# A change to a kernel

A Trainium2 kernel in raw Bass. Each change is traced through the code before it is run; then its result is given, and at the end why.

## The inputs

From the reference program:

~~~python
D_MODEL = 1024
BATCH = 1
SEQ = 128
DEPTH = 2
DEC_BATCH = 1
DEC_SEQ = 512
PAST_LEN = 128
GRID_W = 64
EPS = 1e-6
N_MOD = 6
SSD_HEADDIM = 64
SSD_HEADS = D_MODEL // SSD_HEADDIM
SSD_INNER = SSD_HEADS * SSD_HEADDIM
SSD_GROUPS = 2
SSD_STATE = 128
SSD_CONV_W = 3
SSD_CHUNK = 128
SSD_XBC = SSD_INNER + 2 * SSD_GROUPS * SSD_STATE
SC_WIDTH = D_MODEL
SC_CONV_W = 3
MIX0_IN = SSD_INNER + SSD_XBC + 2 * SSD_HEADS + 3 * SC_WIDTH
MIX0_OUT = SSD_INNER + SC_WIDTH
NA_HEAD_DIM = 64
NA_HEADS = D_MODEL // NA_HEAD_DIM
NA_INNER = NA_HEADS * NA_HEAD_DIM
NA_KH = 8
NA_KW = 16
Q_BLOCK = 128
D_FF = ((8 * D_MODEL // 3 + 255) // 256) * 256
FFN_CONV_W = 3
N_SSD_LAYERS = (DEPTH + 1) // 2
N_NA_LAYERS = DEPTH // 2
kernel_name = 'hybrid_ssd_conv_natten_prefix_dit_step'
~~~

The reference program's inputs, by name, type and shape:

~~~text
x_prompt: float32 [1, 128, 1024]
x_sample: float32 [1, 512, 1024]
state_ssd: float32 [1, 1, 2, 16, 64, 128]
cache_k: float32 [1, 1, 128, 16, 64]
cache_v: float32 [1, 1, 128, 16, 64]
c: float32 [1, 1024]
c_ctx: float32 [1024]
ada_w: float32 [2, 1024, 6144]
ada_b: float32 [2, 6144]
norm_mix_g: float32 [2, 1024]
norm_ffn_g: float32 [2, 1024]
ssd_w_in: float32 [1, 1024, 5664]
ssd_conv_w: float32 [1, 3, 1536]
ssd_conv_b: float32 [1, 1536]
ssd_dt_bias: float32 [1, 2, 16]
ssd_a_log: float32 [1, 2, 16]
ssd_d: float32 [1, 2, 16]
ssd_norm_g: float32 [1, 1024]
sc_conv_w: float32 [1, 3, 1024]
mix0_w_out: float32 [1, 2048, 1024]
na_w_qkv: float32 [1, 1024, 3072]
na_rpb: float32 [1, 16, 15, 31]
na_w_out: float32 [1, 1024, 1024]
ffn_w_gate: float32 [2, 1024, 2816]
ffn_w_up: float32 [2, 1024, 2816]
ffn_conv_w: float32 [2, 3, 2816]
ffn_w_down: float32 [2, 2816, 1024]
final_norm_g: float32 [1024]
~~~

## The kernel

This version passes the check below. Parts that the changes do not touch are left out, as marked.

~~~python
from contextlib import ExitStack, contextmanager
import concourse.bass as bass
from concourse import mybir
F32 = mybir.dt.float32
F32R = mybir.dt.float32r
I32 = mybir.dt.int32
ALU = mybir.AluOpType
ACT = mybir.ActivationFunctionType
P = 128
D = 1024
C = D // P
NCTX, NLAT = 128, 512
PAD = 4
LAT0 = NCTX + PAD
T = LAT0 + NLAT
HALF = T // 2
NB0 = HALF - LAT0
HEADS, HD, NS = 16, 64, 128
GROUPS = 2
LC = NLAT // P
NC = LC + 1
EPS = 1e-6
GRID_W = 64
ROWS = NLAT // GRID_W
QW, SPAN = 16, 32
# ... lines 26 to 30 left out
FF = 2816
FC = FF // P
FA = 12
FB = FC - FA
KINDS = 5
K_DA, K_SUM, K_DT, K_END, K_DEC = range(KINDS)
RAW, RING = 2, 4
MODS = 6
DEPTH = 2
OUT_ACT, OUT_DVE = (0, 2), (1, 3, 4)
OWN = 3
# ... lines 42 to 47 left out
MIX_SLOTS = 4 * C
OUT_SLOTS = 2 * C
QKV_SLOTS = 3 * C
NA_SLOTS = C
SLOT_IN = 0
SLOT_MIX = SLOT_IN + IN_SLOTS
SLOT_OUT = SLOT_MIX + MIX_SLOTS
FFN_SLOTS = 2 * FC + 2 * 2 * C
SLOT_FFN = [SLOT_OUT + OUT_SLOTS, SLOT_OUT + OUT_SLOTS + FFN_SLOTS + QKV_SLOTS + NA_SLOTS]
SLOT_QKV = SLOT_FFN[0] + FFN_SLOTS
SLOT_NA = SLOT_QKV + QKV_SLOTS
ALL_SLOTS = SLOT_FFN[1] + FFN_SLOTS
TILE_MIX = IN_SLOTS
TILE_OUT = TILE_MIX + MIX_SLOTS
FFN_TILES = 2 * FC + 2 * C
TILE_FFN = [TILE_OUT + C, TILE_OUT + C + FFN_TILES + QKV_SLOTS + C]
TILE_QKV = TILE_FFN[0] + FFN_TILES
TILE_NA = TILE_QKV + QKV_SLOTS
# ... lines 66 to 68 left out
R_C, R_CCTX, R_NMIX, R_NFFN, R_FIN, R_SNORM, R_CW, R_CB = 0, 8, 16, 32, 48, 56, 64, 100
R_ADAB, R_SCW = P, P + 96
R_FW = [2 * P, 3 * P]
XBC = 12
WIN = [32, 24, 8, 0]
# ... lines 74 to 78 left out
    def did(self, ins):
        ins.then_inc(self.sem, 1)
        self.n += 1
    def wait(self):
        self.eng.wait_ge(self.sem, self.base + self.n)
    def then_wait(self, ins):
        self.did(ins)
        self.wait()
    @contextmanager
    def loop(self, count, per):
        start = self.base + self.n
        with self.eng.Fori(0, count) as i:
            self.base, self.n = start + i * per, 0
            yield i
            assert self.n == per, f"steps per iteration: {self.n}"
        self.base, self.n = start + count * per, 0
def trunk(nc, x_prompt, x_sample, state_ssd, cache_k, cache_v, c, c_ctx, ada_w, ada_b, norm_mix_g, norm_ffn_g,
# ... lines 96 to 100 left out
    with ExitStack() as ctx:
# ... lines 102 to 110 left out
        act_hi = sb("act_hi", [P, C * T], F32R)
# ... lines 112 to 123 stand in the diff
        csil_w = sb("csil_w", [P, C, ADA_COLS])
# ... lines 125 to 129 left out
        mod = sb("mod", [P, DEPTH * MODS, C, 2])
        scale_a = sb("scale_a", [P, C, 2])
# ... lines 132 to 135 left out
        def at(name, off, shape, dt=F32):
            n = 4
            for s in shape[1:]:
                n *= s
            assert off + n <= arena_bytes, (name, off + n, arena_bytes)
            return nc.alloc_sbuf_tensor_at(name, shape, dt, offset=at_base + off)
# ... lines 142 to 144 left out
        AFTER = X0 + CT
        ROW = 2592
# ... lines 147 to 155 left out
        rinv = at("rinv", AFTER + ROW, [P, T])
# ... lines 157 to 159 left out
        acc = at("acc", N0, [P, T])
# ... lines 161 to 166 stand in the diff
        first += [nc.alloc_sbuf_tensor_at(f"first{5 + n}", [P, C, 2 * P], F32, offset=first_lo_at + n * 2 * C * P * 4) for n in range(2)]
        xs = at("xs", 0, [P, C * T])
        xs_lo = at("xs_lo", 0, [P, C * T], F32R)
# ... lines 170 to 204 left out
        fg = [at("fg0", FA * T * 4, [P, T + 2]), at("fg1", FA * T * 4 + ROW, [P, T + 2])]
        ft = [at("ft0", FA * T * 4 + 2 * ROW, [P, T]), at("ft1", FA * T * 4 + 3 * ROW, [P, T])]
        fe = [at("fe0", FA * T * 4 + 4 * ROW, [P, T]), at("fe1", FA * T * 4 + 5 * ROW, [P, T])]
        fa = [at("fa0", FA * T * 4 + 6 * ROW, [P, T]), at("fa1", AFTER + FA * T * 4, [P, T])]
        TQ = NLAT + NCTX
        kt = at("kt", 0, [P, C * TQ])
        qt = at("qt", C * TQ * 4, [P, C * TQ])
        vwin = at("vwin", 2 * C * TQ * 4, [P, 8 * P])
# ... lines 213 to 222 left out
        bias = na("bias", [P, 2, 3, 384])
        vs = na("vs", [P, TQ])
# ... lines 225 to 238 left out
        ps = ctx.enter_context(nc.psum_tensor("ps", [P, 8, 512], F32))
        S = {n: sem(n) for n in (
# ... lines 241 to 245 left out
            "squares_ready squares_used squares_summed roots_ready token_inverse rinv_spread scaled_ready rinv_ready pool_scaled act_high "
            "act_ready x_spilled x_reloaded wdt_loaded wdt_ready dt_summed sc_ready sums_ready group_summed "
# ... lines 248 to 254 stand in the diff
        V = lambda s: ps[:, 2 * s:2 * s + 2, 0:HALF]
# ... lines 256 to 262 stand in the diff
        def rows(dram, k0, k1, col):
            return dram.rearrange("(k p) n -> p k n", p=P)[:, k0:k1, bass.ds(col, P)]
# ... lines 265 to 268 left out
        def _(sp):
# ... lines 270 to 380 left out
            for s in range(2):
                sp.wait_ge(S[f"tile_free{s}"], TILE_QKV // 2)
            sp.dma_start(x_dram, x[:]).then_inc(S["x_spilled"], 16)
            def windows_of(h):
                return [bass.AP(tensor=tab_dram.tensor, offset=h * (DR * TABW) + r * TABW, ap=[[1, QW], [TABW, ROWS], [1, 48]])
                        for r in range(ROWS)]
            def window_load(hh, windows):
# ... lines 388 to 393 stand in the diff
            sp.dma_start(vc[:], cache_v[0, 0].rearrange("s h d -> s (h d)")).then_inc(S["caches_loaded"], 16)
# ... lines 395 to 419 left out
        def _(pool):
# ... lines 421 to 439 left out
            def norm(n):
                pool.wait_ge(S["rinv_ready"], n + 1)
                for q in range(C - OWN):
                    g.tensor_tensor(nx[:, q], x[:, (OWN + q) * T:(OWN + q + 1) * T], rinv[:], ALU.mult).then_inc(S["pool_scaled"], 1)
# ... lines 444 to 447 left out
                low(SLOT_IN, 0, s)
# ... lines 449 to 459 stand in the diff
            pool.wait_ge(S["x_spilled"], 32)
# ... lines 461 to 463 left out
            with pool.Fori(0, C) as i:
                for hh in range(2):
                    pool.wait_ge(S[f"win_loaded{hh}"], 128 * i + 128)
                    pool.wait_ge(S["bias_used"], 2 * i + hh + 1)
                    for t in range(3):
                        dst = bias[:, hh, t, 0:256].rearrange("p (k r c) -> p k r c", k=2, r=ROWS)
                        w = win[:, hh, :, TSTART[t]:TSTART[t] + SPAN].rearrange("p r (k c) -> p k r c", k=2)
                        m = masks[:, t, :].rearrange("p (k c) -> p k c", k=2).unsqueeze(2).broadcast_to([P, 2, ROWS, QW])
                        last = g.tensor_tensor(dst, w, m, ALU.add)
                    last.then_inc(S["bias_ready"], 1)
# ... lines 474 to 480 stand in the diff
        def chunk_of(buf, k, cols=slice(0, T)):
            return buf[:, k * T + cols.start:k * T + cols.stop]
# ... lines 483 to 489 stand in the diff
                    hi, lo = w_hi[:, s, k * P:k * P + P], w_lo[:, s, k * P:k * P + P]
                    start, stop = first and k == ks[0], last and k == ks[-1]
                    for h in range(2):
                        cols = slice(h * HALF, h * HALF + HALF)
                        out = ps[:, 2 * tset + h, 0:HALF]
                        t.matmul(out, hi, chunk_of(src_hi, k0 + k, cols), start=start, stop=False)
                        t.matmul(out, hi, chunk_of(src_lo, k0 + k, cols), start=False, stop=False)
# ... lines 497 to 502 stand in the diff
            def tile_free(tb, per, i, k):
# ... lines 504 to 514 stand in the diff
                    pe.wait_ge(S["mod_ready"], 1 + C)
                pe.wait_ge(S["squares_used"], C * (n + 1))
                token_sums(bank, P).then_inc(S["squares_summed"], 1)
# ... lines 518 to 522 left out
            def norm_spread(n):
                bank = 2 if n == 0 else 6
                pe.wait_ge(S["token_inverse"], n + 1)
                t.matmul(ps[:, bank + 1, 0:P], rinv_t[:, LC, 0:1].broadcast_to([P, P]), ident[:], start=True, stop=True
                         ).then_inc(S["rinv_spread"], 1)
# ... lines 528 to 535 stand in the diff
                    for b in range(2):
# ... lines 537 to 719 left out
            with pe.Fori(0, 2) as i:
                for q in range(ADA_STEPS):
                    pair, n = q // 2, q % 2
                    slot = SLOT_OUT + 4 * pair
                    if n == 0:
                        for k in range(2):
                            pe.wait_ge(S["low_split"], slot + k + 1 + 8 * i)
                            tile_free(TILE_OUT + 2 * pair, 4, i, k)
# ... lines 728 to 745 stand in the diff
# ... lines 746 to 766 left out
            def turn_out(i, k):
# ... lines 768 to 770 left out
# ... lines 771 to 781 stand in the diff
                bank = 4 + 2 * (s % 2)
# ... lines 783 to 794 stand in the diff
# ... lines 795 to 800 left out
            for s in range(2):
                pe.wait_ge(S[f"tile_free{s}"], TILE_NA // 2)
# ... lines 803 to 866 left out
# ... lines 867 to 875 stand in the diff
            token_sums(0, 0).then_inc(S["token_sums"], 1)
        @block.scalar
        def _(act):
            a = nc.scalar.activation
            st = Steps(act, S["act"])
            def split(b, i, s):
                act.wait_ge(S[f"raw_loaded{s % RAW}"], slot16(b, i, s))
                if not (isinstance(i, int) and b + s + 4 * i < RING):
                    act.wait_ge(S["slot_used"], b + s - RING + 1 + 4 * i)
                a(w_hi[:, s], raw[:, s % RAW], ACT.Copy).then_inc(S["high_split"], 1)
            def used(b, i, s):
                act.wait_ge(S["slot_used"], b + s + 1 + 4 * i)
            def square(n, src, c):
                if not (n == 0 and isinstance(c, int) and c == 0):
                    act.wait_ge(S["squares_used"], C * n + c)
                a(sq[:], src[:, bass.ds(c * T, T)], ACT.Square).then_inc(S["squares_ready"], 1)
            def root(n):
                bank = 3 if n == 0 else 7
                a(eps[:, 1:2], eps[:, 0:1], ACT.Sqrt)
                act.wait_ge(S["squares_summed"], n + 1)
                a(root_t.rearrange("p n q -> p (n q)"), ps[:, bank, P:P + 2 * NC], ACT.Sqrt, scale=1.0 / D, bias=eps[:, 0:1]
# ... lines 897 to 906 stand in the diff
                scaled(n, c)
                for lo, hi, stream in STREAMS:
                    ins = a(act_hi[:, bass.ds(c * T + lo, hi - lo)], nt[:, s, lo:hi], ACT.Identity,
                            bias=mod[:].rearrange("p m c s -> p (m c s)")[:, bass.ds((shift * C + c) * 2 + stream, 1)])
                ins.then_inc(S["act_high"], 1)
            def normed_all(n, shift):
                with act.Fori(0, OWN // 2) as i:
                    for s in range(2):
                        normed(n, 2 * i + s, s, shift)
                normed(n, OWN - 1, (OWN - 1) % 2, shift)
                for q in range(C - OWN):
                    c0 = OWN + q
                    act.wait_ge(S["pool_scaled"], (C - OWN) * (n - (n > 0)) + q + 1)
                    for lo, hi, stream in STREAMS:
                        ins = a(nx[:, q, lo:hi], nx[:, q, lo:hi], ACT.Identity, scale=scale_a[:, c0, stream:stream + 1],
# ... lines 922 to 931 stand in the diff
                a(arow[:], ps[:, bank, :], ACT.Copy).then_inc(S["row_copied"], 1)
            act.wait_ge(S["par_ready"], 1)
            a(csth[:].rearrange("p s k -> p (s k)"), par[:, R_C:R_C + 2 * C], ACT.Tanh, scale=0.5).then_inc(S["csil_tanh"], 1)
# ... lines 935 to 999 left out
                    a(F(cgs[:]), V(1), ACT.Copy).then_inc(S["tile_free1"], 1)
# ... lines 1001 to 1004 left out
                    act.wait_ge(S["tile_free0"], (TILE_MIX + 4 * j0) // 2 + 2 + 2 * i)
# ... lines 1006 to 1017 left out
            act.wait_ge(S["tile_free1"], TILE_OUT // 2)
# ... lines 1019 to 1028 left out
            def only_splits(b, count):
                with act.Fori(0, count) as i:
                    for s in range(4):
                        split(b + 4, i, s)
            def tiles_added(n, b, tb, last_slot, splits):
                def turn(i, splits):
                    for s in range(4):
                        if splits:
                            split(b + 4, i, s)
# ... lines 1038 to 1043 stand in the diff
                                a(gx[:, k], x[:, bass.ds((2 * i + k) * T, T)], ACT.Copy, scale=par[:, bass.ds(R_FIN + k + 2 * i, 1)]
                                  ).then_inc(S["gx_ready"], 1)
# ... lines 1046 to 1051 left out
            def out_turn(i, pair):
                b = SLOT_OUT + 4 + 4 * pair
                for s in range(2):
                    split(b, 2 * i, s)
# ... lines 1056 to 1064 stand in the diff
            def ffn(lay):
                b, tb = SLOT_FFN[lay], TILE_FFN[lay]
                f = lay * FC
# ... lines 1068 to 1081 stand in the diff
                    tb += 2 * nf
                    if f0 == 0:
                        only_splits(b, C // 2)
# ... lines 1085 to 1093 stand in the diff
                for h in range(2):
                    ins = a(vtok[:, 4 * h:4 * h + 4, bass.ds((4 * i + s) * P, P)],
                            ps[:, 4 + 2 * (s % 2) + h, :].rearrange("p (w n) -> p w n", w=4), ACT.Copy)
                ins.then_inc(S["v_taken"], 1)
            with act.Fori(0, 2) as i:
                for s in range(4):
                    split(SLOT_QKV + 4, i, s)
# ... lines 1101 to 1117 stand in the diff
                act.wait_ge(S["scores_taken"], 10 * i + u + 3)
# ... lines 1119 to 1153 left out
            act.dma_start(new_k[0, 0].rearrange("s h d -> s (h d)"), kc[:]).then_inc(S["k_stored"], 16)
# ... lines 1155 to 1164 stand in the diff
            a(root_t.rearrange("p n q -> p (n q)"), ps[:, 0, 0:2 * NC], ACT.Sqrt, scale=1.0 / D, bias=eps[:, 0:1]
              ).then_inc(S["token_roots"], 1)
            act.wait_ge(S["token_roots"], 2)
            for n in OUT_ACT:
                st.then_wait(a(outs[:, n, :], outs[:, n, :], ACT.Copy, scale=rinv_t[:, n, 0:1]))
# ... lines 1170 to 1172 left out
        def _(dve):
# ... lines 1174 to 1176 left out
            def used(b, i, s):
                dve.wait_ge(S["slot_used"], b + s + 1 + 4 * i)
            def bcast(ap, axis, shape):
                return ap.unsqueeze(axis).broadcast_to(shape)
# ... lines 1181 to 1197 left out
            def add_squares(n, c0):
                dve.wait_ge(S["squares_ready"], C * n + c0 + 1)
                if not (n == 0 and isinstance(c0, int) and c0 == 0):
                    dve.wait_ge(S["squares_used"], C * n + c0)
                tt(acc[:], acc[:], sq[:], ALU.add).then_inc(S["squares_used"], 1)
# ... lines 1203 to 1215 left out
            st.then_wait(ts(qf[:, 3:4], qf[:, 0:1], float(QW // 2), None, ALU.min))
            kcf, dist, ok = (qf[:, 4 + n * SPAN:4 + (n + 1) * SPAN] for n in range(3))
            for n, last_col in enumerate((31.0, 31.0, 23.0)):
                st.then_wait(ts(dist, kcf, qf[:, 1 + n:2 + n], -1.0, ALU.add, ALU.mult))
                st.then_wait(ts(dist, dist, last_col, None, ALU.add))
                st.then_wait(ts(ok, dist, 0.0, None, ALU.is_ge))
                st.then_wait(stt(masks[:, n, :], dist, float(QW - 1), ok, ALU.is_le, ALU.mult))
# ... lines 1223 to 1230 stand in the diff
            st.then_wait(tt(mod[:, 0:2].rearrange("p m c s -> p (m c) s"), ps[:, 5, 0:4 * C].rearrange("p (m s) -> p m s", s=2),
# ... lines 1232 to 1236 left out
            ins.then_inc(S["mod_ready"], 1)
            def norm_times(src, c0, s, gain):
                if gain is None:
                    for lo, hi, stream in STREAMS:
                        ins = stt(nt[:, s, lo:hi], src[:, bass.ds(c0 * T + lo, hi - lo)],
                                  scale_a[:].rearrange("p c s -> p (c s)")[:, bass.ds(2 * c0 + stream, 1)], rinv[:, lo:hi], ALU.mult, ALU.mult)
# ... lines 1243 to 1248 stand in the diff
                    for dst in (act_hi, act_lo):
                        st.did(v.tensor_copy(dst[:].rearrange("p (c t) -> p c t", c=C)[:, :, NCTX:LAT0],
                                             zeros[:].rearrange("p (c t) -> p c t", c=C)))
                if n > 1:
                    inverse(n)
                else:
                    st.wait()
# ... lines 1256 to 1429 left out
                    stt(F(zs[:]), F(zs[:]), 1.0, V(0), ALU.add, ALU.mult).then_inc(S["tile_free0"], 1)
# ... lines 1431 to 1445 left out
                    dve.wait_ge(S["tile_free1"], tb // 2 + 1 + 2 * i)
                    tt(F(gpad[:, 1:T + 1]), V(0), F(cgs[:]), ALU.mult).then_inc(S["tile_free0"], 1)
# ... lines 1448 to 1460 left out
                    tt(F(yb[:, bass.ds(j * T, T)]), V(1), F(cgs[:]), ALU.mult).then_inc(S["tile_free1"], 1)
# ... lines 1462 to 1472 left out
            def residual(slots, k, m, sec, n=None):
                dve.wait_ge(S["slot_used"], slots)
                for bank, lo, hi, col0, stream in PIECES:
                    dst = x[:, bass.ds(m * T + col0, hi - lo)]
                    gate = mod[:].rearrange("p m c s -> p (m c s)")[:, bass.ds(2 * (sec * C + m) + stream, 1)]
                    ins = stt(dst, ps[:, 2 * k + bank, lo:hi], gate, dst, ALU.mult, ALU.add)
                ins.then_inc(S[f"tile_free{k}"], 1)
# ... lines 1480 to 1514 stand in the diff
                                down(i, m)
# ... lines 1516 to 1524 left out
                    b, tb = b + 2 * C, tb + C
            def copy_out(i, k):
                m = 2 * i + k
# ... lines 1528 to 1558 stand in the diff
            dve.sem_inc(S["scores_taken"], 2)
            dve.sem_inc(S["pt_ready"], 2)
            dve.sem_inc(S["o_ready"], 2)
# ... lines 1562 to 1567 stand in the diff
            def queries(i, h):
# ... lines 1569 to 1571 left out
                v.tensor_copy(qz[hp, h, NLAT:TQ], qt[hp, bass.ds(i * TQ + NLAT, NCTX)]).then_inc(S["q_taken"], 1)
# ... lines 1573 to 1624 left out
            outputs_low(C - 1)
# ... lines 1626 to 1636 stand in the diff
            v.reciprocal(rinv_t, root_t).then_inc(S["token_roots"], 1)
            dve.wait_ge(S["token_roots"], 2)
            for n in OUT_DVE:
                ts(outs[:, n, :], outs[:, n, :], rinv_t[:, n, 0:1], None, ALU.mult).then_inc(S["out_scaled"], 1)
# ... lines 1641 to 1659 left out
~~~

## The check

Each version is built for the chip and then run in the instruction-level simulator with its race detector on. The run must end, and the outputs must be finite and agree with the reference within bounds. A version can fail by a data race, a semaphore race, a deadlock, NaN or inf, wrong values, a read of memory that it has not written, or a refusal by the build. The simulator fills memory that was never written with NaN and refuses most reads of bytes that still belong to an earlier tile.

## Change 1, to the kernel above

~~~diff
--- before.py
+++ after.py
@@ -112,12 +112,17 @@
         outs_at = -(-nc.sbuf_base // 32) * 32
         act_lo = sb("act_lo", [P, C * T], F32R)
         assert nc.sbuf_base == outs_at + C * T * 4, (nc.sbuf_base, outs_at)
+        act_both = nc.alloc_sbuf_tensor_at("act_both", [P, 2, C, T], F32R, offset=outs_at - C * T * 4)
         ident = sb("ident", [P, P])
         ones = sb("ones", [P, P])
         eps = sb("eps", [P, 2])
         zeros = sb("zeros", [P, C * PAD])
         tri_at = -(-nc.sbuf_base // 32) * 32
         tri = sb("tri", [P, 4, P])
+        pads = nc.alloc_sbuf_tensor_at("pads", [P, 2, C, PAD], F32R, offset=tri_at)
+        wsum = nc.alloc_sbuf_tensor_at("wsum", [P, FC], F32, offset=tri_at + 256)
+        gb = nc.alloc_sbuf_tensor_at("gb", [P, 2, 2], F32, offset=tri_at + 352)
+        wb = nc.alloc_sbuf_tensor_at("wb", [P, 2, 2], F32, offset=tri_at + 384)
         par = sb("par", [P, 4 * P])
         halfw = sb("halfw", [P, 48])
         csil = sb("csil", [P, C, 2])
@@ -161,6 +166,7 @@
         sq = at("sq", N0 + ROW, [P, T])
         arow = at("arow", N0 + ROW, [P, ADA_N])
         frow = at("frow", 0, [2, 2 * D])
+        spread = at("spread", 118752, [P, T])
         first_at = [2 * CT, AFTER + 4 * ROW, AFTER + 4 * ROW + 8192, AFTER + 4 * ROW + 16384,
                     (arena_bytes - 2 * D * 4) // 32 * 32]
         first = [at(f"first{n}", o, [P, C, 2 * P]) for n, o in enumerate(first_at)]
@@ -248,7 +254,7 @@
             "group_ready prep_ready xtok_ready xtok_taken ctok_ready ctok_taken rows_ready rows_exp seg_ready "
             "seg_exp m_ready hf_ready hf_taken hb_ready hb_taken y_ready cstate_ready cstate_taken cstate_stored "
             "h0_loaded gate_tanh csil_tanh sums_exp dt_exp a_exp wdt_high yb_high xin_ready conv_scaled conv_ready "
-            "conv_tanh ffn_conv ffn_gelu ffn_ready ffn_high yb_ready q_taken v_windowed v_transposed v_taken "
+            "conv_tanh scale_ready act_free ffn_mid ffn_up ffn_conv ffn_gelu ffn_ready ffn_high yb_ready q_taken v_windowed v_transposed v_taken "
             "caches_loaded kc_transposed kc_ready attn_copied scores_ready scores_taken probs_ready pt_ready "
             "pt_copied o_ready o_taken o_transposed o_high o_low win_loaded0 win_loaded1 bias_ready bias_used "
             "gx_ready gx_turned out_copied token_sums token_roots out_scaled stored k_stored dve act pool").split()}
@@ -256,7 +262,9 @@
         F = lambda a: a.rearrange("p (b n) -> p b n", b=2)
         PIECES = [(0, 0, NCTX, 0, 1), (0, LAT0, HALF, LAT0, 0), (1, 0, HALF, HALF, 0)]
         STREAMS = [(0, NCTX, 1), (LAT0, T, 0)]
-        SCALED = [0, OWN, OWN + C, 2 * OWN + C, 3 * OWN + C]
+        HALVES = [(0, NCTX + PAD // 2), (NCTX + PAD // 2, T)]
+        SCALED = [0, OWN]
+        DEFERRED = {2: (3, 4, R_NFFN), 3: (MODS, MODS + 1, R_NMIX + C), 4: (MODS + 3, MODS + 4, R_NFFN + C)}
         block = ctx.enter_context(nc.Block())
         def slot16(b, i, s):
             return 16 * ((b + s) // RAW + 1) + 16 * (4 // RAW) * i
@@ -388,6 +396,7 @@
                 for r in range(ROWS):
                     sp.dma_start(win[QW * r:QW * r + QW, hh], windows[r]).then_inc(S[f"win_loaded{hh}"], 16)
             sp.wait_ge(S["act_ready"], 4 * C)
+            sp.wait_ge(S["squares_summed"], 4)
             sp.wait_ge(S["x_spilled"], 32)
             sp.wait_ge(S["table_stored"], 16)
             sp.dma_start(kc[:], cache_k[0, 0].rearrange("s h d -> s (h d)")).then_inc(S["caches_loaded"], 16)
@@ -449,11 +458,9 @@
             with pool.Fori(0, SLOT_FFN[0] // 4) as i:
                 for s in range(4):
                     low(SLOT_IN + 4, i, s)
-            norm(2)
             with pool.Fori(0, (SLOT_QKV - SLOT_FFN[0]) // 4) as i:
                 for s in range(4):
                     low(SLOT_FFN[0] + 4, i, s)
-            norm(3)
             with pool.Fori(0, (SLOT_NA - SLOT_QKV) // 4 - 1) as i:
                 for s in range(4):
                     low(SLOT_QKV + 4, i, s)
@@ -474,7 +481,6 @@
             with pool.Fori(0, NA_SLOTS // 4) as i:
                 for s in range(4):
                     low(SLOT_NA + 4, i, s)
-            norm(4)
             with pool.Fori(0, (ALL_SLOTS - SLOT_FFN[1]) // 4 - 1) as i:
                 for s in range(4):
                     low(SLOT_FFN[1] + 4, i, s)
@@ -483,7 +489,7 @@
         @block.tensor
         def _(pe):
             t = nc.tensor
-            def half_slot(tset, s, ks, src_hi, src_lo, first, last, k0=0, before=None):
+            def half_slot(tset, s, ks, src_hi, src_lo, first, last, k0=0, before=None, frees=False):
                 for k in ks:
                     if before is not None:
                         pe.wait_ge(S[before[0]], before[1] + k)
@@ -497,6 +503,8 @@
                     for h in range(2):
                         cols = slice(h * HALF, h * HALF + HALF)
                         mm = t.matmul(ps[:, 2 * tset + h, 0:HALF], lo, chunk_of(src_hi, k0 + k, cols), start=False, stop=stop)
+                    if frees and not stop:
+                        mm.then_inc(S["act_free"], 1)
                 return mm
             def slot_ready(b, i, s):
                 pe.wait_ge(S["low_split"], b + s + 1 + 4 * i)
@@ -504,11 +512,17 @@
                 n = tb + k
                 if not (isinstance(i, int) and n + per * i < 2):
                     pe.wait_ge(S[f"tile_free{k % 2}"], n // 2 + (per // 2) * i)
-            def whole_tile(b, i, s, tb, per, k, norm=None):
+            def whole_tile(b, i, s, tb, per, k, norm=None, frees=False, between=None):
                 slot_ready(b, i, s)
                 tile_free(tb, per, i, k)
-                before = ("act_ready", C * norm + 1) if norm is not None and s == 0 else None
-                half_slot(k % 2, s, range(C), act_hi, act_lo, True, True, before=before).then_inc(S["slot_used"], 1)
+                before = ("act_ready", C * norm + 1) if norm is not None else None
+                if between is None:
+                    mm = half_slot(k % 2, s, range(C), act_hi, act_lo, True, True, before=before, frees=frees)
+                else:
+                    half_slot(k % 2, s, range(C // 2), act_hi, act_lo, True, False, before=before)
+                    between()
+                    mm = half_slot(k % 2, s, range(C // 2, C), act_hi, act_lo, False, True, before=before)
+                mm.then_inc(S["slot_used"], 1)
             def norm_stats(n):
                 bank = 3 if n == 0 else 7
                 if n == 1:
@@ -528,8 +542,13 @@
                 for q in range(LC):
                     mm = t.matmul(ps[:, bank, q * P:q * P + P], rinv_t[:, q, 0:1].broadcast_to([P, P]), ident[:], start=True, stop=True)
                 mm.then_inc(S["rinv_spread"], 1)
-            def act_ready(n):
-                pe.wait_ge(S["act_ready"], n)
+            def first_tiles(n, b, tb, after=None):
+                for s in range(4):
+                    whole_tile(b, 0, s, tb, 4, s, norm=n if s == 0 else None, between=(lambda: norm_spread(n)) if s == 1 else None)
+                    if s == 0:
+                        norm_stats(n)
+                    if after is not None:
+                        after(s)
             def ada_step(bank, step, q):
                 pe.wait_ge(S["ada_loaded"], 16 * step + 16)
                 for k in range(2):
@@ -728,18 +747,21 @@
                             half_slot(k, k, range(C), act_hi, yb_lo, True, False, before=("yb_ready", 1)).then_inc(S["slot_used"], 1)
                             ada_step(5, ADA_STEPS * C + 2 * pair + k + ADA_STEPS * i, 2 * pair + k)
                     pe.wait_ge(S["low_split"], slot + 2 + n + 1 + 8 * i)
-                    half_slot(n, 2 + n, range(C // 2), act_lo, xs_lo, False, False, before=("act_ready", C + 1))
+                    half_slot(n, 2 + n, range(C // 2), act_lo, xs_lo, False, False, before=("act_ready", C + 1), frees=n == 1)
                     if q == ADA_STEPS - 2:
                         pe.wait_ge(S["row_copied"], C + 1 + i)
                         pe.wait_ge(S["mod_ready"], 1 + C + i)
                         ada_columns(4, 0)
-                    half_slot(n, 2 + n, range(C // 2, C), act_lo, xs_lo, False, True, before=("act_ready", C + 1)).then_inc(S["slot_used"], 1)
+                    half_slot(n, 2 + n, range(C // 2, C), act_lo, xs_lo, False, True, before=("act_ready", C + 1), frees=n == 1
+                              ).then_inc(S["slot_used"], 1)
             def ffn(lay):
                 b, tb, ready = SLOT_FFN[lay], TILE_FFN[lay], lay * FC
                 for f0, nf in FPARTS:
-                    with pe.Fori(0, nf // 2) as i:
+                    if f0 == 0:
+                        first_tiles((2, 4)[lay], b, tb)
+                    with pe.Fori(1 if f0 == 0 else 0, nf // 2) as i:
                         for s in range(4):
-                            whole_tile(b, i, s, tb, 4, s, norm=(2, 4)[lay] if f0 == 0 else None)
+                            whole_tile(b, i, s, tb, 4, s)
                     b, tb, ready = b + 2 * nf, tb + 2 * nf, ready + nf
                     def down_tile(i, m, between=None):
                         k = m % 2
@@ -771,11 +793,7 @@
                 for n in range(LC):
                     t.transpose(ps[:, 4 + k, n * P:n * P + P], gx[:, k, LAT0 + n * P:LAT0 + n * P + P], ident[:])
                 t.transpose(ps[:, 6 + k, 0:P], gx[:, k, 0:NCTX], ident[:]).then_inc(S["gx_turned"], 1)
-            norm_stats(2)
-            norm_spread(2)
             ffn(0)
-            norm_stats(3)
-            norm_spread(3)
             def v_windows(i, s):
                 pe.wait_ge(S["v_windowed"], 4 * i + s + 1)
                 pe.wait_ge(S["v_taken"], 4 * i + s + 1)
@@ -783,12 +801,13 @@
                 for w in range(8):
                     mm = t.transpose(ps[:, bank + w // 4, (w % 4) * P:(w % 4) * P + P], vwin[:, w * P:w * P + P], ident[:])
                 mm.then_inc(S["v_transposed"], 1)
-            with pe.Fori(0, 2) as i:
-                for s in range(4):
-                    whole_tile(SLOT_QKV, i, s, TILE_QKV, 4, s, norm=3)
-                    if s > 0:
-                        v_windows(i, s - 1)
-                v_windows(i, 3)
+            first_tiles(3, SLOT_QKV, TILE_QKV, after=lambda s: v_windows(0, s - 1) if s > 0 else None)
+            v_windows(0, 3)
+            for s in range(4):
+                whole_tile(SLOT_QKV, 1, s, TILE_QKV, 4, s)
+                if s > 0:
+                    v_windows(1, s - 1)
+            v_windows(1, 3)
             pe.wait_ge(S["caches_loaded"], 32)
             pe.wait_ge(S["v_taken"], 2 + C)
             for n in range(C):
@@ -867,9 +886,7 @@
             pe.wait_ge(S["o_low"], C + 1)
             for part in range(2):
                 for s in range(4):
-                    whole_tile(SLOT_NA + 4 * part, 0, s, TILE_NA + 4 * part, 4, s)
-            norm_stats(4)
-            norm_spread(4)
+                    whole_tile(SLOT_NA + 4 * part, 0, s, TILE_NA + 4 * part, 4, s, frees=4 * part + s == C - 1)
             ffn(1)
             pe.wait_ge(S["squares_used"], 6 * C)
             pe.wait_ge(S["tile_free0"], (TILE_FFN[1] + FFN_TILES) // 2)
@@ -897,10 +914,18 @@
                   ).then_inc(S["roots_ready"], 1)
             def inverse(n):
                 bank = 2 if n == 0 else 6
+                dst = spread if n in DEFERRED else rinv
                 act.wait_ge(S["rinv_spread"], 2 * n + 1)
-                a(rinv[:, 0:NCTX], ps[:, bank + 1, 0:P], ACT.Copy)
+                a(dst[:, 0:NCTX], ps[:, bank + 1, 0:P], ACT.Copy)
                 act.wait_ge(S["rinv_spread"], 2 * n + 2)
-                a(rinv[:, LAT0:T], ps[:, bank, :], ACT.Copy).then_inc(S["rinv_ready"], 1)
+                a(dst[:, LAT0:T], ps[:, bank, :], ACT.Copy).then_inc(S["rinv_ready"], 1)
+            def scaled_high(n, c):
+                if isinstance(c, int) and c == 0 or not isinstance(c, int):
+                    act.wait_ge(S["scale_ready"], n - 1)
+                for lo, hi, stream in STREAMS:
+                    ins = a(act_hi[:, bass.ds(c * T + lo, hi - lo)], x[:, bass.ds(c * T + lo, hi - lo)], ACT.Copy,
+                            scale=scale_a[:].rearrange("p c s -> p (c s)")[:, bass.ds(2 * c + stream, 1)])
+                ins.then_inc(S["act_high"], 1)
             def scaled(n, c):
                 act.wait_ge(S["scaled_ready"], SCALED[n] + 1 + c)
             def normed(n, c, s, shift):
@@ -922,10 +947,9 @@
                                 bias=mod[:, shift, c0, stream:stream + 1])
                     st.then_wait(ins)
                     a(act_hi[:, c0 * T:c0 * T + T], nx[:, q], ACT.Copy).then_inc(S["act_high"], 1)
-            def norm(n, shift):
+            def late_inverse(n):
                 root(n)
                 inverse(n)
-                normed_all(n, shift)
             def copy_row(bank, steps, squared):
                 act.wait_ge(S["ada_used"], steps)
                 act.wait_ge(S["squares_used"], squared)
@@ -1038,6 +1062,8 @@
                         if s in last_slot:
                             k = last_slot.index(s)
                             act.wait_ge(S[f"tile_free{k}"], tb // 2 + 1 + i)
+                            if n == 3:
+                                scaled_high(n, 2 * i + k)
                             square(n, x, 2 * i + k)
                             if n == 5:
                                 act.wait_ge(S["gx_turned"], 2 * i + k + 1)
@@ -1056,9 +1082,16 @@
                 if pair == 1:
                     copy_row(5, ADA_STEPS * (C + 1) + ADA_STEPS * i, 2 * C + 2 + 4 * i)
                 for k in range(2):
+                    m = 2 * pair + k + 4 * i
                     split(b, 2 * i, 2 + k)
+                    if m == C - 2:
+                        act.wait_ge(S["slot_used"], SLOT_OUT + OUT_SLOTS - 2)
+                        for c0 in range(C - 2):
+                            scaled_high(2, c0)
                     act.wait_ge(S[f"tile_free{k}"], TILE_OUT // 2 + pair + 1 + 2 * i)
-                    square(2, x, 2 * pair + k + 4 * i)
+                    if m >= C - 2:
+                        scaled_high(2, m)
+                    square(2, x, m)
             for i in range(2):
                 for pair in range(2):
                     out_turn(i, pair)
@@ -1068,14 +1101,16 @@
                 for f0, nf in FPARTS:
                     with act.Fori(0, nf // 2) as i:
                         for k in range(2):
-                            used(b, i, 2 * k)
+                            n = f + f0 + k + 1 + 2 * i
                             w1 = par[:, bass.ds(R_FW[lay] + FC + f0 + k + 2 * i, 1)]
-                            a(F(ft[k][:]), V(0), ACT.Copy, scale=w1)
-                            a(F(fg[k][:, 1:T + 1]), V(0), ACT.Copy).then_inc(S["tile_free0"], 1)
+                            act.wait_ge(S["tile_free0"], (tb + 2 * k) // 2 + 1 + 2 * i)
+                            a(ft[k][:], fg[k][:, 1:T + 1], ACT.Copy, scale=w1).then_inc(S["ffn_mid"], 1)
                             split(b + 4, i, 2 * k)
-                            act.wait_ge(S["ffn_conv"], f + f0 + k + 1 + 2 * i)
-                            a(fe[k][:], ft[k][:], ACT.Gelu_apprx_tanh).then_inc(S["ffn_gelu"], 1)
-                            act.wait_ge(S["tile_free1"], (tb + 2 * k) // 2 + 1 + 2 * i)
+                            act.wait_ge(S["ffn_conv"], n)
+                            for stream, (lo, hi) in enumerate(HALVES):
+                                ins = a(fe[k][:, lo:hi], ft[k][:, lo:hi], ACT.Gelu_apprx_tanh, bias=gb[:, k, stream:stream + 1])
+                            ins.then_inc(S["ffn_gelu"], 1)
+                            act.wait_ge(S["ffn_up"], n)
                             a(f_hi[:, bass.ds((2 * i + k) * T, T)], fa[k][:], ACT.Copy).then_inc(S["ffn_high"], 1)
                             split(b + 4, i, 2 * k + 1)
                     b += 2 * nf
@@ -1085,9 +1120,9 @@
                     else:
                         tiles_added(3 + 2 * lay, b, tb, [1, 3], b + 2 * C < ALL_SLOTS)
                     b, tb = b + 2 * C, tb + C
-            norm(2, 3)
+            late_inverse(2)
             ffn(0)
-            norm(3, MODS)
+            late_inverse(3)
             act.sem_inc(S["v_taken"], 2)
             def v_taken(i, s):
                 act.wait_ge(S["v_transposed"], 4 * i + s + 1)
@@ -1101,17 +1136,7 @@
                     v_taken(i, s)
             act.wait_ge(S["kc_transposed"], 1)
             a(kct[:].rearrange("p (b n) -> p b n", b=2), ps[:, 4:6, :], ACT.Copy).then_inc(S["kc_ready"], 1)
-            only_splits(SLOT_QKV + C, 2)
-            with act.Fori(0, 2) as i:
-                for s in range(4):
-                    used(SLOT_QKV + 2 * C, i, s)
-                    q0 = (4 * i + s) * TQ
-                    scale = HD ** -0.5
-                    a(qt[:, bass.ds(q0 + NLAT, NCTX)], ps[:, 2 * (s % 2), 0:NCTX], ACT.Copy, scale=scale)
-                    a(qt[:, bass.ds(q0, NB0)], ps[:, 2 * (s % 2), LAT0:HALF], ACT.Copy, scale=scale)
-                    a(qt[:, bass.ds(q0 + NB0, HALF)], ps[:, 2 * (s % 2) + 1, 0:HALF], ACT.Copy, scale=scale
-                      ).then_inc(S[f"tile_free{s % 2}"], 1)
-                    split(SLOT_QKV + 2 * C + 4, i, s)
+            only_splits(SLOT_QKV + C, 4)
             act.sem_inc(S["probs_ready"], 2)
             act.sem_inc(S["pt_copied"], 2)
             def probs(i, u):
@@ -1155,10 +1180,17 @@
             act.wait_ge(S["k_stored"], 32)
             for part in range(2):
                 for s in range(4):
+                    m = 4 * part + s
                     split(SLOT_NA + 4 * part + 4, 0, s)
-                    act.wait_ge(S[f"tile_free{s % 2}"], (TILE_NA + 4 * part + s) // 2 + 1)
-                    square(4, x, 4 * part + s)
-            norm(4, MODS + 3)
+                    if m == C - 1:
+                        for c0 in range(C - 1):
+                            act.wait_ge(S["act_free"], 4 * (C - 1) + c0 + 1)
+                            scaled_high(4, c0)
+                    act.wait_ge(S[f"tile_free{s % 2}"], (TILE_NA + m) // 2 + 1)
+                    if m == C - 1:
+                        scaled_high(4, m)
+                    square(4, x, m)
+            late_inverse(4)
             ffn(1)
             a(eps[:, 1:2], eps[:, 0:1], ACT.Sqrt)
             act.wait_ge(S["token_sums"], 1)
@@ -1223,8 +1255,11 @@
                 ins = ts(masks[:, n, :], masks[:, n, :], 1.0, BIG, ALU.subtract, ALU.mult)
                 st.did(ins)
             def inverse(n):
-                st.did(v.memset(rinv[:, NCTX:LAT0], 0.0))
+                if n not in DEFERRED:
+                    st.did(v.memset(rinv[:, NCTX:LAT0], 0.0))
                 dve.wait_ge(S["roots_ready"], n + 1)
+                if n in DEFERRED:
+                    st.then_wait(v.memset(spread[:, NCTX:LAT0], -1.0))
                 v.reciprocal(rinv_t, root_t).then_inc(S["token_inverse"], 1)
             inverse(0)
             dve.wait_ge(S["first_turned"], C // 2)
@@ -1243,6 +1278,21 @@
                 else:
                     ins = stt(nt[:, s], src[:, bass.ds(c0 * T, T)], par[:, bass.ds(gain + c0, 1)], rinv[:], ALU.mult, ALU.mult)
                 ins.then_inc(S["scaled_ready"], 1)
+            def deferred_start(n):
+                shift, sec, gain = DEFERRED[n]
+                stt(scale_a[:], mod[:, sec], 1.0, bcast(par[:, gain:gain + C], 2, [P, C, 2]), ALU.add, ALU.mult).then_inc(S["scale_ready"], 1)
+                st.then_wait(v.memset(pads[:].bitcast(F32), 0.0))
+                st.then_wait(v.tensor_copy(pads[:, 0, :, 0:PAD:PAD - 1], mod[:, shift]))
+                st.then_wait(tt(pads[:, 1, :, 0:PAD:PAD - 1], mod[:, shift], pads[:, 0, :, 0:PAD:PAD - 1], ALU.subtract))
+            def deferred_low(n, c):
+                dve.wait_ge(S["act_high"], C * n + 1 + c)
+                if isinstance(c, int):
+                    v.tensor_copy(act_both[:, :, c, NCTX:LAT0], pads[:, :, c, :])
+                for lo, hi, stream in STREAMS:
+                    cols = bass.ds(c * T + lo, hi - lo)
+                    ins = stt(act_lo[:, cols], x[:, cols], scale_a[:].rearrange("p c s -> p (c s)")[:, bass.ds(2 * c + stream, 1)],
+                              act_hi[:, cols], ALU.mult, ALU.subtract)
+                ins.then_inc(S["act_ready"], 1)
             def norm_start(n, sec=None, gain=None):
                 if sec is not None:
                     st.did(stt(scale_a[:], mod[:, sec], 1.0, bcast(par[:, gain:gain + C], 2, [P, C, 2]), ALU.add, ALU.mult))
@@ -1480,35 +1530,61 @@
                 if n is not None:
                     add_squares(n, m)
             dve.wait_ge(S["x_reloaded"], 16)
-            with dve.Fori(0, 2) as i:
+            deferred_start(2)
+            for i in range(2):
                 for pair in range(2):
                     if pair == 1:
                         dve.wait_ge(S["mod_turned"], C + 1 + i)
                         modulation((SECS - 2) * C + C * i, ps[:, 4, 0:2 * C])
                     for k in range(2):
-                        residual(SLOT_OUT + 4 * pair + 3 + k + 8 * i, k, 2 * pair + k + 4 * i, 2, 2)
+                        m = 2 * pair + k + 4 * i
+                        residual(SLOT_OUT + 4 * pair + 3 + k + 8 * i, k, m, 2, 2 if m < C - 1 else None)
+                        if m == C - 2:
+                            for c0 in range(C - 1):
+                                dve.wait_ge(S["act_free"], 3 * (C - 1) + c0 + 1)
+                                deferred_low(2, c0)
+            deferred_low(2, C - 1)
+            add_squares(2, C - 1)
             def ffn(lay):
                 b, tb, f = SLOT_FFN[lay], TILE_FFN[lay], lay * FC
-                for k in range(2):
-                    st.did(v.memset(fg[k][:, 0:1], 0.0))
-                    st.did(v.memset(fg[k][:, T + 1:T + 2], 0.0))
+                st.then_wait(tt(wsum[:], par[:, R_FW[lay]:R_FW[lay] + FC], par[:, R_FW[lay] + FC:R_FW[lay] + 2 * FC], ALU.add))
+                st.did(stt(wsum[:], wsum[:], -1.0, par[:, R_FW[lay] + 2 * FC:R_FW[lay] + 3 * FC], ALU.mult, ALU.subtract))
+                inverse((2, 4)[lay])
                 new_sum()
+                dve.wait_ge(S["rinv_ready"], (3, 5)[lay])
                 for f0, nf in FPARTS:
-                    with st.loop(nf // 2, 2) as i:
+                    with st.loop(nf // 2, 6) as i:
                         for k in range(2):
                             n = f + f0 + k + 1 + 2 * i
+                            edges = fg[k][:, NCTX + 1:LAT0 + 1:PAD - 1]
+                            used(b, i, 2 * k)
+                            tt(F(fg[k][:, 1:T + 1]), V(0), F(spread[:]), ALU.mult).then_inc(S["tile_free0"], 1)
                             dve.wait_ge(S["tile_free0"], (tb + 2 * k) // 2 + 1 + 2 * i)
+                            st.did(v.tensor_copy(fg[k][:, 0:T + 2:T + 1], edges))
+                            st.then_wait(ts(gb[:, k, :], edges, wsum[:, bass.ds(f0 + k + 2 * i, 1)], None, ALU.mult))
+                            dve.wait_ge(S["ffn_mid"], n)
                             w = R_FW[lay] + f0 + k + 2 * i
                             conv(par, w, w + 2 * FC, T, fg[k], ft[k]).then_inc(S["ffn_conv"], 1)
                             used(b, i, 2 * k + 1)
                             dve.wait_ge(S["ffn_gelu"], n)
-                            tt(F(fa[k][:]), V(1), F(fe[k][:]), ALU.mult).then_inc(S["tile_free1"], 1)
+                            tt(F(ft[k][:]), V(1), F(spread[:]), ALU.mult).then_inc(S["tile_free1"], 1)
+                            dve.wait_ge(S["tile_free1"], (tb + 2 * k) // 2 + 1 + 2 * i)
+                            for lo, hi, stream in ((0, NCTX + PAD // 2, NCTX), (NCTX + PAD // 2, T, LAT0 - 1)):
+                                ins = stt(fa[k][:, lo:hi], ft[k][:, lo:hi], ft[k][:, stream:stream + 1], fe[k][:, lo:hi], ALU.subtract, ALU.mult)
+                            ins.then_inc(S["ffn_up"], 1)
                             dve.wait_ge(S["ffn_high"], n)
                             cols = bass.ds((2 * i + k) * T, T)
                             tt(f_lo[:, cols], fa[k][:], f_hi[:, cols], ALU.subtract).then_inc(S["ffn_ready"], 1)
                     b, tb = b + 2 * nf, tb + 2 * nf
                     def down(i, m):
-                        residual(b + 2 * m + 2 + 4 * i, m % 2, 2 * i + m, lay * MODS + 5, 3 + 2 * lay if f0 > 0 else None)
+                        stats = 3 + 2 * lay if f0 > 0 else None
+                        residual(b + 2 * m + 2 + 4 * i, m % 2, 2 * i + m, lay * MODS + 5, stats if stats != 3 else None)
+                        if stats == 3:
+                            deferred_low(3, 2 * i + m)
+                            add_squares(3, 2 * i + m)
+                    if f0 > 0 and lay == 0:
+                        deferred_start(3)
+                        st.then_wait(v.tensor_copy(act_both[:, :, :, NCTX:LAT0], pads[:]))
                     if f0 == 0 or lay == 0:
                         with dve.Fori(0, C // 2) as i:
                             for m in range(2):
@@ -1528,31 +1604,41 @@
                 dve.wait_ge(S["gx_turned"], m + 3)
                 v.tensor_copy(outs[:, 0:LC, bass.ds(m * P, P)], ps[:, 4 + k, :].rearrange("p (c n) -> p c n", c=LC))
                 v.tensor_copy(outs[:, LC, bass.ds(m * P, P)], ps[:, 6 + k, 0:P]).then_inc(S["out_copied"], 1)
-            norm_start(2, 4, R_NFFN)
-            norm(2, x, act_hi, act_lo, shift=3)
             ffn(0)
-            norm_start(3, MODS + 1, R_NMIX + C)
-            norm(3, x, act_hi, act_lo, shift=MODS)
-            def reversed_tokens(dst, off, k):
-                v.tensor_copy(dst[:, bass.ds(off, HALF)], ps[:, 2 * k + 1, HALF - 1::-1][:, 0:HALF])
-                v.tensor_copy(dst[:, bass.ds(off + HALF, NB0)], ps[:, 2 * k, HALF - 1:LAT0 - 1:-1])
-                return v.tensor_copy(dst[:, bass.ds(off + NLAT, NCTX)], ps[:, 2 * k, 0:NCTX])
+            inverse(3)
+            def take(k, dst, off, lat, pieces):
+                v.tensor_copy(wb[:, k, :], ps[:, 2 * k, NCTX:LAT0:PAD - 1])
+                for bank, lo, hi, col0, at_ in pieces:
+                    src, by = ps[:, 2 * k + bank, lo:hi], spread[:, col0:col0 + hi - lo]
+                    if lat and bank + lo > 0:
+                        src, by = ps[:, 2 * k + bank, hi - 1::-1][:, 0:hi - lo], spread[:, col0 + hi - lo - 1:col0 - 1:-1]
+                    ins = tt(dst[:, bass.ds(off + at_, hi - lo)], src, by, ALU.mult)
+                ins.then_inc(S[f"tile_free{k}"], 1)
+            REVERSED = [(1, 0, HALF, HALF, 0), (0, LAT0, HALF, LAT0, HALF), (0, 0, NCTX, 0, NLAT)]
+            FORWARD = [(0, LAT0, HALF, LAT0, 0), (1, 0, HALF, HALF, NB0), (0, 0, NCTX, 0, NLAT)]
             dve.wait_ge(S["x_spilled"], 32)
+            dve.wait_ge(S["rinv_ready"], 4)
             with dve.Fori(0, 2) as i:
                 for s in range(4):
+                    k = s % 2
                     used(SLOT_QKV, i, s)
-                    reversed_tokens(vs, 0, s % 2).then_inc(S[f"tile_free{s % 2}"], 1)
-                    dve.wait_ge(S[f"tile_free{s % 2}"], (TILE_QKV + s) // 2 + 1 + 2 * i)
+                    take(k, vs, 0, True, REVERSED)
+                    dve.wait_ge(S[f"tile_free{k}"], (TILE_QKV + s) // 2 + 1 + 2 * i)
                     dve.wait_ge(S["v_taken"], 4 * i + s + 2)
                     flat = vs[:, 0:NLAT]
                     windows = bass.AP(tensor=flat.tensor, offset=flat.offset, ap=[flat.ap[0], [8, 7], [GRID_W, ROWS], [1, QW]])
-                    v.tensor_copy(vwin[:, 0:7 * P].rearrange("p (w r c) -> p w r c", w=7, r=ROWS), windows)
-                    v.tensor_copy(vwin[:, 7 * P:8 * P], vs[:, NLAT:TQ]).then_inc(S["v_windowed"], 1)
+                    ts(vwin[:, 0:7 * P].rearrange("p (w r c) -> p w r c", w=7, r=ROWS), windows, wb[:, k, 1:2], None, ALU.add)
+                    ts(vwin[:, 7 * P:8 * P], vs[:, NLAT:TQ], wb[:, k, 0:1], None, ALU.add).then_inc(S["v_windowed"], 1)
                     dve.wait_ge(S["v_windowed"], 4 * i + s + 1)
             with dve.Fori(0, 2) as i:
                 for s in range(4):
+                    k, off = s % 2, (4 * i + s) * TQ
                     used(SLOT_QKV + C, i, s)
-                    reversed_tokens(kt, (4 * i + s) * TQ, s % 2).then_inc(S[f"tile_free{s % 2}"], 1)
+                    take(k, kt, off, True, REVERSED)
+                    dve.wait_ge(S[f"tile_free{k}"], (TILE_QKV + C + s) // 2 + 1 + 2 * i)
+                    for lo, hi, stream in ((0, NLAT, 1), (NLAT, TQ, 0)):
+                        cols = bass.ds(off + lo, hi - lo)
+                        ts(kt[:, cols], kt[:, cols], wb[:, k, stream:stream + 1], None, ALU.add)
             dve.wait_ge(S["x_spilled"], 32)
             v.memset(bias[:].rearrange("p h t n -> p (h t) n")[:, :, 256:384], 0.0).then_inc(S["attn_copied"], 1)
             dve.sem_inc(S["bias_used"], 2)
@@ -1562,6 +1648,16 @@
             dve.sem_inc(S["o_taken"], 2)
             dve.sem_inc(S["o_low"], 1)
             st.then_wait(v.memset(qz[:], 0.0))
+            with st.loop(2, 8) as i:
+                for s in range(4):
+                    k, off = s % 2, (4 * i + s) * TQ
+                    used(SLOT_QKV + 2 * C, i, s)
+                    take(k, qt, off, False, FORWARD)
+                    dve.wait_ge(S[f"tile_free{k}"], (TILE_QKV + 2 * C + s) // 2 + 1 + 2 * i)
+                    for lo, hi, stream in ((0, NLAT, 1), (NLAT, TQ, 0)):
+                        cols = bass.ds(off + lo, hi - lo)
+                        st.did(ts(qt[:, cols], qt[:, cols], wb[:, k, stream:stream + 1], HD ** -0.5, ALU.add, ALU.mult))
+            st.wait()
             for s in range(2):
                 dve.wait_ge(S[f"tile_free{s}"], TILE_NA // 2)
             dve.wait_ge(S["kc_ready"], 1)
@@ -1626,11 +1722,14 @@
             dve.wait_ge(S["x_reloaded"], 32)
             dve.wait_ge(S["k_stored"], 32)
             new_sum()
-            for part in range(2):
-                for s in range(4):
-                    residual(SLOT_NA + 4 * part + s + 1, s % 2, 4 * part + s, MODS + 2, 4)
-            norm_start(4, MODS + 4, R_NFFN + C)
-            norm(4, x, act_hi, act_lo, shift=MODS + 3)
+            deferred_start(4)
+            for m in range(C):
+                residual(SLOT_NA + m + 1, m % 2, m, MODS + 2, 4 if m < C - 1 else None)
+                if m == C - 2:
+                    for c0 in range(C - 1):
+                        deferred_low(4, c0)
+            deferred_low(4, C - 1)
+            add_squares(4, C - 1)
             ffn(1)
             dve.wait_ge(S["out_copied"], C + 2)
             dve.wait_ge(S["token_roots"], 1)
~~~

### Trace

1. Hunks in diff order.
   - Aliases: `act_both` over `act_hi` and `act_lo`; `pads`, `wsum`, `gb`, `wb` over `tri`; `spread` in the arena at 118752.
   - Semaphores `scale_ready`, `act_free`, `ffn_mid`, `ffn_up` are added. `HALVES` and `DEFERRED` are added, and `SCALED` shrinks to two entries.
   - SP: one more wait, `squares_summed` >= 4. Pool: `norm(2)`, `norm(3)`, `norm(4)` removed.
   - PE: `frees`, `between`, `first_tiles`; statistics move between the first tiles of norms 2, 3, 4.
   - ACT: `inverse` writes `spread`; `scaled_high` writes `act_hi` from `x*scale_a`; the FFN gelu gets bias `gb`; Q evacuation moves away.
   - DVE: `deferred_start`, `deferred_low`, FFN evacuation times `spread`, `take` for V, K, Q with `wb` added afterwards.

2. Do the aliases fit? C*T*4 = 8*644*4 = 20608 bytes, which is 644*32, so `act_both` at `outs_at - 20608` lies on `act_hi` then `act_lo` with no gap if `act_hi` ends at `outs_at`. `pads` takes 2*8*4*4 = 256 bytes. `wsum` takes 88 (256..344), `gb` 16 (352..368), `wb` 16 (384..400). All lie within the 2048 bytes of `tri` and do not overlap. The last reader of `tri` is in left-out lines, and so are the arena neighbours of `spread`.

3. Does `act_free` reach its waits? In the output projection `frees=n == 1` marks the odd tiles. The first half gives 4 increments. The second gives 3, because `if frees and not stop` skips the last. Four odd tiles give 28. `deferred_low(2, c0)` waits on 3*7+c0+1, which is 22 for c0 = 0 and 28 for c0 = 6. The final NA tile adds 7 more, and ACT waits on 4*7+c0+1 = 29..35. Every target is reached. Chunk c0 is released only after the last tile's matmuls on it were issued in order, and matmuls complete in program order.

4. May ACT overwrite `act_hi` for norm 2 early? It waits on `slot_used` >= SLOT_OUT+OUT_SLOTS-2. The last pair uses its slots as first, first, last, last. At total minus 2 both `act_hi, yb_lo` halves are finished; the remaining two read `act_lo, xs_lo`. The `x` chunks 0..5 were covered by earlier `tile_free` waits on this queue, and chunks 6 and 7 follow their own. No overlap appears.

5. Does `scale_ready` count? It rises once per `deferred_start`: 1, 2, 3. The waits are n-1 = 1, 2, 3. Rewriting `scale_a` in `deferred_start(3)` comes after `deferred_low(2, 7)`, which waited on `act_high`, so ACT had finished reading the old values.

6. Can norm 2 deadlock? PE tile 0 waits `act_ready` 17+k, supplied by `deferred_low`. `norm_stats(2)` then needs `squares_used`; the last comes from `add_squares(2, C - 1)`, which precedes the DVE `inverse(2)`. ACT takes the root in `late_inverse(2)`, DVE computes the reciprocal, and PE spreads in the middle of tile 1. DVE waits on `rinv_ready` 3 before touching tile 0; PE tile 2 waits for its bank only after the spread. The chain closes. For norm 3 the spread uses banks 6 and 7 inside tile 1, and `v_windows(0, 1)` takes those banks only after `v_windowed`, which needs `spread` copied out first.

7. FFN step count: the loop is now 6 per iteration. Two explicit steps per k give 4, and the old total of 2 belongs to `conv`, one per k. 4+2 = 6. For `gb[:, k]`, the rewrite two tiles later follows `dve.wait_ge(S["ffn_gelu"], n)`. `ft[k]` is rewritten by DVE only after that same wait, so gelu has read it.

8. Now the algebra. The true gate is g = r*W(s*x) + W*shift, with g zero outside each stream. `spread` holds -1 over columns 128..131, so a pad column carrying the shift gives -W*shift. `edges = fg[k][:, NCTX + 1:LAT0 + 1:PAD - 1]` picks token columns 128 and 131. Column 128 is the right neighbour of context token 127. `v.tensor_copy(fg[k][:, 0:T + 2:T + 1], edges)` puts the same value left of context token 0, and column 131's value right of the last latent token. So column 128 must carry the context shift and column 131 the latent shift.

9. The consumers agree. `HALVES` index 0 is columns 0..130 and uses `gb[:, k, 0]`, made from edge 0. The up tile subtracts `ft[:, NCTX]` in the first half and `ft[:, LAT0 - 1]` in the second. V adds `wb[:, k, 1:2]` to latent windows and `wb[:, k, 0:1]` to the 128 context columns, and K and Q do `((0, NLAT, 1), (NLAT, TQ, 0))`. All want column 128 = context, column 131 = latent.

10. What do the columns hold? `v.tensor_copy(pads[:, 0, :, 0:PAD:PAD - 1], mod[:, shift])`: pad column 0 gets stream index 0 and pad column 3 gets stream index 1. Which stream is index 0? `STREAMS = [(0, NCTX, 1), (LAT0, T, 0)]` gives the context columns index 1, and `PIECES` uses 1 for columns 0..127 in the gate. `R_C, R_CCTX = 0, 8` places the sample conditioning first, and the tanh reads `par` as "p s k" from `R_C`. Index 0 is therefore latent.

11. Is the order reversed anywhere afterwards? `deferred_low` copies `pads[:, :, c, :]` unchanged, and `deferred_start(3)` is followed by an unchanged copy of `pads[:]`. The low part subtracts from the same unreversed `mod[:, shift]`. Nothing swaps. So column 128 carries W*shift_latent and column 131 carries W*shift_context: context tokens get the latent shift, and latent tokens the context shift. In the passing code, ACT adds `mod` at `(shift * C + c) * 2 + stream`, with stream 1 for context.

12. How large is the effect? It hits both FFNs, gate and up, and all of Q, K, V, wherever `c` and `c_ctx` give different shifts. These are separate inputs, projected by the same ada weights. The values remain finite: `pads` is zeroed before its two columns are written, all four `spread` pad columns are set, and `wb` is copied from written PSUM columns.

13. Remaining places: the reversed slices in `take` with col0 = 322 and 132 stay positive, and each piece is the right length (322, 190, 128). Each `take` multiply reads one PSUM input and one SBUF input, which is legal for VectorE. Pool's removed norms had supplied `nx`; no printed ACT or DVE line for norms 2..4 reads it now.

14. Weighing: the slots, counts and orders traced all close, while the crossed stream order is present on every schedule and nothing stops the run before comparison. The forecast is a run to the end with finite but wrong outputs, from the unreversed `mod[:, shift]` in `deferred_start`.

Verdict before the run: it gives wrong values (chance of passing: 6 in 100).

### Result

The version read memory that it had not written, or went out of bounds.

~~~text
RuntimeError: Attempt to read data for sbuf tensor act_hi (id: 9) accessed memory that's potentially conflicting with
  - act_both_49 (line 115, 
~~~

## Trying a fix

The message refuses a read of tensor `act_hi` (id 9) because its bytes potentially conflict with `act_both_49`, allocated at line 115; the rest is cut. `deferred_low` and the copy after `deferred_start(3)` write columns 128..131 through `act_both`, while the matmuls read them through `act_hi` and `act_lo`. Step 2 proved the addresses equal, but the simulator keeps ownership by tensor, so equal bytes under another name do not serve. A repair must write each half through its reader's name; renaming every matmul operand would only move the conflict to the other writers. Steps 8 to 11 also hold: column 128 needs context index 1 and column 131 latent index 0, yet `mod[:, shift]` is copied uncrossed. Both the high copy and the low subtraction are mended.

~~~diff
--- before.py
+++ after.py
@@ -113,5 +113,4 @@
         act_lo = sb("act_lo", [P, C * T], F32R)
         assert nc.sbuf_base == outs_at + C * T * 4, (nc.sbuf_base, outs_at)
-        act_both = nc.alloc_sbuf_tensor_at("act_both", [P, 2, C, T], F32R, offset=outs_at - C * T * 4)
         ident = sb("ident", [P, P])
         ones = sb("ones", [P, P])
@@ -1283,10 +1282,13 @@
                 stt(scale_a[:], mod[:, sec], 1.0, bcast(par[:, gain:gain + C], 2, [P, C, 2]), ALU.add, ALU.mult).then_inc(S["scale_ready"], 1)
                 st.then_wait(v.memset(pads[:].bitcast(F32), 0.0))
-                st.then_wait(v.tensor_copy(pads[:, 0, :, 0:PAD:PAD - 1], mod[:, shift]))
-                st.then_wait(tt(pads[:, 1, :, 0:PAD:PAD - 1], mod[:, shift], pads[:, 0, :, 0:PAD:PAD - 1], ALU.subtract))
+                for col, stream in ((0, 1), (PAD - 1, 0)):
+                    value = mod[:, shift, :, stream:stream + 1]
+                    st.then_wait(v.tensor_copy(pads[:, 0, :, col:col + 1], value))
+                    st.then_wait(tt(pads[:, 1, :, col:col + 1], value, pads[:, 0, :, col:col + 1], ALU.subtract))
             def deferred_low(n, c):
                 dve.wait_ge(S["act_high"], C * n + 1 + c)
                 if isinstance(c, int):
-                    v.tensor_copy(act_both[:, :, c, NCTX:LAT0], pads[:, :, c, :])
+                    for part, dst in enumerate((act_hi, act_lo)):
+                        v.tensor_copy(dst[:, c * T + NCTX:c * T + LAT0], pads[:, part, c, :])
                 for lo, hi, stream in STREAMS:
                     cols = bass.ds(c * T + lo, hi - lo)
@@ -1585,5 +1587,6 @@
                     if f0 > 0 and lay == 0:
                         deferred_start(3)
-                        st.then_wait(v.tensor_copy(act_both[:, :, :, NCTX:LAT0], pads[:]))
+                        for part, dst in enumerate((act_hi, act_lo)):
+                            st.then_wait(v.tensor_copy(dst[:].rearrange("p (c t) -> p c t", c=C)[:, :, NCTX:LAT0], pads[:, part]))
                     if f0 == 0 or lay == 0:
                         with dve.Fori(0, C // 2) as i:
~~~

No access uses `act_both` any more, so the pad columns are written and read under one name, and each stream's shift reaches the column its consumers expect. The added `st` steps lie outside every `st.loop`, so its count stays as it was. `act_ready` still rises after both pad copies. The main risk is a fault the early stop hid: `spread` at 118752, or the aliases over `tri`, whose neighbours and last readers are left out. A pass is more likely than not. Chance of passing: 72 in 100.

The patched version passed the check.

The run confirms that the patched version, not run on a chip, ends with outputs within bounds. The patch cures both faults and keeps the change's purpose; it gives up only the single copies through `act_both`, each now two, and the steps in `deferred_start` that fill the edge columns of `pads` go from two to four. No run tested the crossed-stream hunk alone. "Step 2 proved the addresses equal" says too much: that step wrote "if `act_hi` ends at `outs_at`", and the end of `act_hi` was not asserted.

## Why change 1 failed

The deciding rule is the stated check's: most reads under one tensor's name are refused while the bytes belong to another. Before the change no printed line allocated one view over both halves; `norm_start` wrote the pads with `for dst in (act_hi, act_lo)`, the names the matmuls read.

The second fault's rule is that each stream's edge column must carry its own shift.

On a chip both names give the same addresses: 8*644*4 = 20608 bytes per partition, a multiple of 32. The `act_ready` increment sits on the later DVE `stt`, in both versions. This failure alone is therefore only the checker's objection.

The trace in hindsight. Step 2 went wrong. It asked only whether `act_both` "lies on `act_hi` then `act_lo` with no gap", and treated an address match as sufficient. It never asked under which name the pads are written and under which they are read. Step 11 followed the write through `act_both` into the buffer and looked only at its values. Step 12 called the values finite because the bytes that are read have been written, which is not the checker's ownership rule. Step 14's "nothing stops the run before comparison" is therefore false.

The crossed streams of steps 8 to 11 stood in the code. The patched version mends them with `for col, stream in ((0, 1), (PAD - 1, 0))`. Their effect on the outputs was never run, because the name conflict was met first. The recounts of `act_free` (28, then 29..35) and of 6 steps per FFN iteration hold. Step 9 has a slip without consequence: index 0 of `HALVES` is the slice 0:130, which is columns 0..129, not 0..130.

To carry over. When a change adds an overlapping allocation as a convenient view, check for each write through it under which name those bytes are next read; equal addresses do not satisfy this simulator.
